# A change to a kernel

A Trainium2 kernel in Tile. Each change is traced through the code before it is run; then its result is given, and at the end why.

## The inputs

From the reference program:

~~~python
D_MODEL = 1024
BATCH = 1
SEQ = 1024
DEPTH = 1
DEC_BATCH = 8
DEC_SEQ = 1
PAST_LEN = 2048
PAGE_SIZE = 128
HEAD_DIM = 64
N_ATTN_HEADS = 16
D_ATTN = N_ATTN_HEADS * HEAD_DIM
DILATED_CONFIGS = ((128, 1), (512, 4), (2048, 16))
MAX_WINDOW = 2048
ATTN_BLOCK = 128
ROPE_THETA = 10000.0
NEG_INF = -1e30
N_SSM_HEADS = 16
SSM_HEAD_DIM = 64
D_SSM = N_SSM_HEADS * SSM_HEAD_DIM
SSM_GROUPS = 4
D_STATE = 128
CONV_WIDTH = 4
D_CONV = D_SSM + 2 * SSM_GROUPS * D_STATE
SSD_CHUNK = 128
D_MIX = D_ATTN + D_SSM
D_IN = 3 * D_ATTN + D_SSM + D_CONV + N_SSM_HEADS
SPLIT_POINTS = [D_ATTN, 2 * D_ATTN, 3 * D_ATTN, 3 * D_ATTN + D_SSM, 3 * D_ATTN + D_SSM + D_CONV]
D_FF = 4 * D_MODEL
N_MOD = 6
EPS = 1e-6
kernel_name = 'hybrid_dilated_attn_ssd_step'
_drawn_inputs = setup_inputs
def setup_inputs(seed: int = 0) -> dict:
    key = jax.random.key(seed)
    ks = jax.random.split(key, 24)
    f32 = jnp.float32
    win_buf = min(MAX_WINDOW, PAST_LEN)
    def nrm(k, shape, scale):
        return jax.random.normal(k, shape, f32) * scale
    dt0 = jnp.exp(jax.random.uniform(ks[12], (DEPTH, N_SSM_HEADS), f32, math.log(1e-3), math.log(1e-1)))
    return {
        'x_prompt': nrm(ks[0], (BATCH, SEQ, D_MODEL), 1.0),
        'x_sample': nrm(ks[1], (DEC_BATCH, DEC_SEQ, D_MODEL), 1.0),
        'c_prompt': nrm(ks[2], (BATCH, D_MODEL), 1.0),
        'c_sample': nrm(ks[3], (DEC_BATCH, D_MODEL), 1.0),
        'cache_k_win': nrm(ks[4], (DEPTH, DEC_BATCH, win_buf, N_ATTN_HEADS, HEAD_DIM), 1.0),
        'cache_v_win': nrm(ks[5], (DEPTH, DEC_BATCH, win_buf, N_ATTN_HEADS, HEAD_DIM), 1.0),
        'state_conv': nrm(ks[6], (DEPTH, DEC_BATCH, CONV_WIDTH - 1, D_CONV), 1.0),
        'state_ssm': nrm(ks[7], (DEPTH, DEC_BATCH, N_SSM_HEADS, SSM_HEAD_DIM, D_STATE), 0.1),
        'w_ada': nrm(ks[8], (DEPTH, D_MODEL, N_MOD * D_MODEL), 0.5 * D_MODEL ** -0.5),
        'b_ada': nrm(ks[9], (DEPTH, N_MOD * D_MODEL), 0.02),
        'w_in': nrm(ks[10], (DEPTH, D_MODEL, D_IN), D_MODEL ** -0.5),
        'conv_w': nrm(ks[11], (DEPTH, CONV_WIDTH, D_CONV), CONV_WIDTH ** -0.5),
        'conv_b': nrm(ks[13], (DEPTH, D_CONV), 0.02),
        'dt_bias': dt0 + jnp.log(-jnp.expm1(-dt0)),
        'a_log': jnp.log(jax.random.uniform(ks[14], (DEPTH, N_SSM_HEADS), f32, 1.0, 16.0)),
        'd_skip': 1.0 + nrm(ks[15], (DEPTH, N_SSM_HEADS), 0.1),
        'g_attn': 1.0 + nrm(ks[16], (DEPTH, D_ATTN), 0.1),
        'g_ssm': 1.0 + nrm(ks[17], (DEPTH, D_SSM), 0.1),
        'w_out': nrm(ks[18], (DEPTH, D_MIX, D_MODEL), D_MIX ** -0.5),
        'w_up': nrm(ks[19], (DEPTH, D_MODEL, D_FF), D_MODEL ** -0.5),
        'w_down': nrm(ks[20], (DEPTH, D_FF, D_MODEL), D_FF ** -0.5),
        'g_final': 1.0 + nrm(ks[21], (D_MODEL,), 0.1),
    }
def setup_inputs(seed=0):
    import zlib
    import numpy as np
    out = dict(_drawn_inputs(seed))
    spreads = {}
    factors = {}
    for name, (base, spread) in spreads.items():
        noise = np.random.default_rng([zlib.crc32(name.encode()), seed]).standard_normal(out[name].shape)
        drawn = base * np.exp(spread * noise) if base else spread * noise
        out[name] = __import__('jax').numpy.asarray(drawn.astype(out[name].dtype))
    for name, factor in factors.items():
        out[name] = (out[name] * factor).astype(out[name].dtype)
    return out
~~~

## The kernel

This version passes the check below. Parts that the changes do not touch are left out, as marked.

~~~python
import math
from contextlib import ExitStack
import numpy as np
import concourse.bass as bass
import concourse.tile as tile
from concourse import mybir
F32 = mybir.dt.float32
F32R = mybir.dt.float32r
AF = mybir.ActivationFunctionType
OP = mybir.AluOpType
PSUM = bass.MemoryType.PSUM
D = 1024
S = 1024
NB = 8
T = S + NB
KT = 8
NCH = ((0, 352), (352, 704), (704, 1032))
# ... lines 18 to 20 left out
class Trunk:
    def __init__(self, tc, I, O):
        self.tc, self.nc, self.I, self.O = tc, tc.nc, I, O
# ... lines 24 to 26 left out
    def pool(self, es, name, bufs=1, space=None, side=None):
        kw = dict(name=name, bufs=bufs, reuse_waits="tile")
        if space is not None:
            kw["space"] = space
        if side is not None:
            kw["side"] = side
        return es.enter_context(self.tc.tile_pool(**kw))
# ... lines 34 to 39 left out
    def split(self, hi, lo, src):
        self.nc.scalar.copy(hi, src)
        self.nc.vector.tensor_tensor(lo, src, f32(hi), op=OP.subtract)
    def background(self, n=1):
        for _ in range(n):
            if self.bg:
                dst, src = self.bg.pop(0)
                self.nc.sync.dma_start(dst, src)
    def mm3(self, ps, lhi, llo, rhi, rlo, first, last):
        mm = self.nc.tensor.matmul
        mm(ps, lhi, rhi, start=first, stop=False)
        mm(ps, lhi, rlo, start=False, stop=False)
        mm(ps, llo, rhi, start=False, stop=last)
    def rstd(self, pool, out, mean, shape, name):
        nc = self.nc
        w = out.shape[-1]
        t = pool.tile(shape, F32, name=name + "_t")
        t = t[..., :w] if w < shape[-1] else t
        p = slice(0, shape[0])
        nc.scalar.activation(out, mean, AF.Ln, bias=self.eps[p], scale=1.0)
        nc.scalar.activation(out, out, AF.Exp, scale=-0.5)
        nc.vector.tensor_tensor(t, out, out, op=OP.mult)
        nc.vector.scalar_tensor_tensor(t, mean, self.eps[p], t, op0=OP.add, op1=OP.mult)
        nc.vector.tensor_scalar(t, t, -0.5, 1.5, op0=OP.mult, op1=OP.add)
        nc.vector.tensor_tensor(out, out, t, op=OP.mult)
    def constants(self, es):
        nc, I = self.nc, self.I
# ... lines 67 to 90 left out
        nc, I = self.nc, self.I
# ... lines 92 to 116 left out
    def start(self, es, hp, vw, acc):
        nc, I = self.nc, self.I
# ... lines 119 to 140 left out
        ss = sb.tile([128, 9], F32, name="ss")
        nc.vector.memset(ss, 1.0)
        rs = sb.tile([128, 9], F32, name="rs")
# ... lines 144 to 157 left out
        vw.prefetch(0)
# ... lines 159 to 165 left out
        def tile_in(t):
            junk = tp.tile([128, D], F32, name="junk", tag="junk", bufs=1)
            nc.scalar.activation(junk, xt[t], AF.Square, scale=1.0 / 32, accum_out=ss[:, scol(t):scol(t) + 1])
# ... lines 169 to 174 left out
        def rows(ts):
            for t in ts:
                nc.tensor.transpose(rb[:, t * 128:(t + 1) * 128], rs[:, scol(t):scol(t) + 1].to_broadcast([128, 128]), self.ident)
        for t in range(4):
            tile_in(t)
        junk = tp.tile([128, D], F32, name="junk", tag="junk", bufs=1)
        nc.scalar.activation(junk[:NB], xs, AF.Square, scale=1.0 / 32, accum_out=ss[:NB, 4:5])
        self.rstd(sb, rs[:, 0:5], ss[:, 0:5], [128, 5], "rs")
# ... lines 183 to 185 left out
        nc.vector.tensor_copy(xT[:, :, S:T], p[:, 0, 0:64].rearrange("p (k c) -> p k c", c=8))
# ... lines 187 to 197 left out
        rows(range(4))
        nc.tensor.transpose(rbs[:, 0:8], rs[:NB, 4:5].to_broadcast([NB, 128]), self.ident[:NB, :NB])
# ... lines 200 to 203 left out
        for _ in ada:
            pass
# ... lines 206 to 212 left out
        def h_cols(a, b):
            pend = []
            W = b - a
            for k in range(KT + 2):
                if k < KT:
# ... lines 218 to 221 left out
                    pend.append(tmp)
# ... lines 223 to 226 left out
        def make_h(t, before):
            if before:
# ... lines 229 to 233 left out
                elif t == 6:
                    self.mod_sample(tp, xT[:, :, S:T], rbs[:, 0:8], 0, self.h_hi[:, :, S:T], self.h_lo[:, :, S:T])
                    nc.scalar.copy(self.hS[:, :, 0:8], f32(self.h_hi[:, :, S:T]))
                    nc.scalar.copy(self.hS[:, :, 32:40], f32(self.h_lo[:, :, S:T]))
# ... lines 238 to 240 left out
            else:
# ... lines 242 to 244 left out
                if t == 1:
                    self.rstd(sb, rs[:, 5:9], ss[:, 5:9], [128, 5], "rs")
                if t == 2:
                    rows(range(4, 8))
# ... lines 249 to 251 left out
    def mod_sample(self, pool, x, rb, blk, hi, lo):
# ... lines 253 to 257 left out
        self.split(hi, lo, ts)
class WStream:
    def __init__(self, K, pool, specs, raw_bufs=2, bufs=3, dma_ahead=2, parts=1, tag="w", bg=0):
        self.K, self.pool, self.specs = K, pool, specs
        self.raw_bufs, self.bufs, self.da, self.parts, self.tag, self.bg = raw_bufs, bufs, dma_ahead, parts, tag, bg
# ... lines 263 to 265 left out
    def prefetch(self, i):
        while self.nd < min(len(self.specs), i + self.da, self.ns + self.raw_bufs):
            shape, loads = self.specs[self.nd]
            t = self.pool.tile(list(shape), F32, name=self.tag + "_raw", tag=self.tag + "_raw", bufs=self.raw_bufs)
            for sl, src in loads:
                self.K.nc.sync.dma_start(t[sl], src)
            self.raw[self.nd] = t
            self.nd += 1
    def step(self, n=1):
        for _ in range(n):
            if self.ns >= min(len(self.specs), self.got + self.bufs):
                return
            i = self.ns
            self.prefetch(i)
            shape = list(self.specs[i][0])
            if self.pos == 0:
                self.out[i] = [self.pool.tile(shape, F32R, name=self.tag + x, tag=self.tag + x, bufs=self.bufs)
                               for x in ("_hi", "_lo")]
            L = shape[1] * shape[2] // self.parts
            sl = slice(self.pos * L, self.pos * L + L)
            flat = lambda t: t.rearrange("p k n -> p (k n)")[:, sl]
            self.K.split(*[flat(t) for t in (*self.out[i], self.raw[i])])
            self.pos += 1
            if self.pos == self.parts:
                self.pos = 0
                self.raw.pop(i)
                self.ns += 1
                self.prefetch(self.ns)
    def split_to(self, n):
        n = min(n, len(self.specs))
        while self.ns < n:
            m = self.ns
            self.step()
            assert (self.ns, self.pos) != (m, 0), "no room"
    def get(self, i):
        self.got = i
        self.split_to(i + 1)
        self.prefetch(self.ns)
        self.K.background(self.bg)
        return self.out.pop(i)
ALL = slice(None)
class Side:
    def __init__(self, gen, rate=1.0):
        self.gen, self.rate, self.debt = gen, rate, 0.0
    def advance(self, cost):
        self.debt += cost * self.rate
        while self.gen is not None and self.debt > 0:
            try:
                self.debt -= next(self.gen)
            except StopIteration:
                self.gen = None
    def finish(self):
        for _ in self.gen or ():
            pass
        self.gen, self.debt = None, 0.0
    def start(self, gen):
        self.finish()
        self.gen = gen
def run(main, *sides, finish=True):
    for cost in main:
        for s in sides:
            s.advance(cost)
    if finish:
        for s in sides:
            s.finish()
def chain(*gens):
    for g in gens:
        yield from g
class InProj:
    def win(self, a, b, k0=0, k1=KT):
        return self.I["w_in"][0].rearrange("(k p) n -> p k n", p=128)[:, k0:k1, a:b]
    def token_gemm(self, acc, tiles, kk, W, consume, consume_s, make_h=None):
        nc = self.nc
        for t in range(9):
# ... lines 340 to 342 left out
            for k in range(KT):
                hi, lo = tiles[k // kk]
                whi, wlo = hi[:, k % kk, :W], lo[:, k % kk, :W]
# ... lines 346 to 364 left out
    def v_stream(self, wp):
        specs = []
        for a, b in self.VCUTS:
            for kq in range(4):
                e = min(b, 1024)
                loads = [((ALL, ALL, slice(0, e - a)), self.win(2048 + a, 2048 + e, 2 * kq, 2 * kq + 2))]
                if b > 1024:
                    loads.append(((ALL, ALL, slice(e - a, b - a)), self.win(6144, 6160, 2 * kq, 2 * kq + 2)))
                specs.append(([128, 2, b - a], loads))
        return WStream(self, wp, specs, raw_bufs=4, bufs=5, dma_ahead=4, tag="vw")
    def proj_v_dt(self, acc, ws, sd, st, make_h):
# ... lines 376 to 378 left out
        for ci, (a, b) in enumerate(self.VCUTS):
            W, e = b - a, min(b, 1024)
            def consume(t, ps):
# ... lines 382 to 386 left out
                if t == 2 or t == 5:
                    ws.split_to(4 * ci + 5)
# ... lines 389 to 391 left out
            tiles = [ws.get(4 * ci + i) for i in range(4)]
            yield from self.token_gemm(acc, tiles, 2, W, consume, consume_s, make_h if ci == 0 else None)
# ... lines 394 to 396 left out
    def proj_qk(self, acc, wp, st):
        nc = self.nc
        seq = [(isq, c) for c in range(4) for isq in (True, False)]
        specs = [([128, KT, 256], [((ALL, ALL, ALL), self.win(c0, c0 + 256))])
                 for c0 in [(0 if isq else 1024) + 256 * c for isq, c in seq]]
        ws = WStream(self, wp, specs, raw_bufs=1, bufs=2, dma_ahead=1, parts=4, tag="cw")
        late = []
        for ci, (isq, c) in enumerate(seq):
            o = 0 if isq else 2
            col = c * 256
            def rope(out, ps, n, cos, sin):
                c = cos.unsqueeze(1).unsqueeze(1).to_broadcast([n, 4, 2, 32])
                s = sin.unsqueeze(1).unsqueeze(1).to_broadcast([n, 4, 2, 32])
                A = st.tile([128, 4, 2, 32], F32, name="rA", tag="rA")
# ... lines 411 to 417 left out
            def consume(t, ps):
# ... lines 419 to 421 left out
                late.append((dst[t * 128:(t + 1) * 128, col:col + 256], r))
                if len(late) > 1:
                    nc.sync.dma_start(*late.pop(0))
                if t % 2:
                    ws.step()
# ... lines 427 to 431 left out
            tiles = [ws.get(ci)]
            yield from self.token_gemm(acc, tiles, KT, 256, consume, consume_s)
            nc.sync.dma_start(*late.pop(0))
        nc.gpsimd.dma_start(self.q_s_d, self.q_s)
        nc.gpsimd.dma_start(self.O["k_win_sample"][:, 2047, :], self.k_s)
    def feat_gemm(self, acc, wt, col, consume):
        hi, lo = wt
        for a, b in NCH:
            ps = acc.tile([128, 512], F32, name="acc", tag="acc")
            for k in range(KT):
                w0, w1 = hi[:, k, col:col + 128], lo[:, k, col:col + 128]
# ... lines 443 to 446 left out
            self.cw.step()
            yield 1750
    def xbc_tile(self, acc, wt, col, ft, pp, out):
# ... lines 450 to 452 left out
        yield from self.feat_gemm(acc, wt, col, lambda a, b, ps: nc.scalar.copy(pre[:, 3 + a:3 + b], ps))
        nc.vector.tensor_scalar(out, pre[:, 0:S], self.vec[:, 48 + ft:49 + ft], self.vec[:, 112 + ft:113 + ft],
                                op0=OP.mult, op1=OP.add)
        for i in range(1, 4):
            j = 48 + 16 * i + ft
            nc.vector.scalar_tensor_tensor(out, pre[:, i:i + S], self.vec[:, j:j + 1], out, op0=OP.mult, op1=OP.add)
        nc.gpsimd.tensor_copy(self.preS[:, ft, :], pre[:, S:S + 11])
    def z_tile(self, acc, wt, col, out):
        yield from self.feat_gemm(acc, wt, col, lambda a, b, ps: self.nc.scalar.copy(out[:, a:b], ps))
class SSD:
# ... lines 463 to 506 left out
    def ssd_chunks(self, g, xc, yT, W, P):
# ... lines 508 to 536 left out
        def stage1b(c):
            cb = cbs[c]
            xdt, xw, Bt, CB = prep[c]
            dec = W.tile([128, 4, 128], F32, name="dec", tag="dec", bufs=2)
            for h in range(4):
                nc.vector.tensor_scalar(dec[:, h], cb[:, h], self.cum[:, c, 4 * g + h:4 * g + h + 1], 0.0,
                                        op0=OP.subtract, op1=OP.min)
            nc.scalar.activation(dec, dec, AF.Exp)
            nc.gpsimd.tensor_tensor(dec, dec, CB.unsqueeze(1).to_broadcast([128, 4, 128]), op=OP.mult)
            if c > 0:
                nc.scalar.activation(cb, cb, AF.Exp)
            prep[c] = (xdt, xw, Bt, dec)
# ... lines 549 to 553 left out
        def stage2(c, hT):
            sl = slice(c * 128, (c + 1) * 128)
            xdt, xw, Bt, G = prep.pop(c)
            Cs = cbs.pop(c)
# ... lines 558 to 603 left out
        hl = W.tile([128, 2, 128], F32, name="hl", tag="dec", bufs=2)
# ... lines 605 to 609 left out
    def ssd_tail(self, g, yT, zs, W, P):
        nc = self.nc
        for hf in range(2):
            sl = slice(512 * hf, 512 * hf + 512)
            sq = []
            for j in range(2):
# ... lines 616 to 618 left out
                sq.append(q)
# ... lines 620 to 632 left out
            for j in range(2):
                k = 136 + 2 * g + j
                nc.vector.scalar_tensor_tensor(yT[j][:, sl], yT[j][:, sl], self.vec[:, k:k + 1], r, op0=OP.mult, op1=OP.mult)
                nc.gpsimd.dma_start(self.yT_d[2 * g + j, :, sl], yT[j][:, sl])
            yield 500
class Sample:
# ... lines 639 to 650 left out
        of = o.rearrange("p r c -> p (r c)")
        nc.sync.dma_start(self.O["conv_prompt"], of[0:3])
        nc.sync.dma_start(self.O["conv_sample"][:, 2, :], of[3:11])
    def sample_ssd(self, sb, misc):
        nc, I = self.nc, self.I
# ... lines 656 to 698 left out
        live = {}
        def load(b):
            st = sb.tile([128, 8, 128], F32, name="stS", tag="stS", bufs=3)
            nc.sync.dma_start(st, I["state_ssm"][0, b].rearrange("(hp a) p n -> (a p) hp n", a=2))
            bb = sb.tile([128, 8, 128], F32, name="bbS", tag="bbS")
            nc.sync.dma_start(bb, bass.AP(tensor=self.bc_d.tensor, offset=self.bc_d.offset + b * 128,
                                          ap=[[0, 128], [NB * 128, 8], [1, 128]]))
            live[b] = st, bb
        load(0)
        yield 4000
        for b in range(NB):
            st, bb = live.pop(b)
# ... lines 711 to 721 left out
            if b + 1 < NB:
                load(b + 1)
# ... lines 724 to 738 left out
        self.rstd(sb, r, mn, [128, 4, NB], "rsS")
# ... lines 740 to 743 left out
    def decode(self, sb, misc):
        nc, I = self.nc, self.I
        rows = (slice(1920, 2048), slice(1536, 2048, 4), slice(0, 2048, 16))
# ... lines 747 to 749 left out
        q_s, k_s = [sb.tile([128, D], F32, name="dkv", tag="dkv", bufs=4)[:NB] for _ in range(2)]
# ... lines 751 to 759 left out
        def fetch(n, src):
            b, c = divmod(n, 3)
            t = sb.tile([128, D], F32, name="dkv", tag="dkv", bufs=4)
            nc.sync.dma_start(t, src[b, rows[c], :])
# ... lines 764 to 772 left out
        for n in range(24):
            b, c = divmod(n, 3)
            pd = kvs.pop(n)
# ... lines 776 to 793 left out
        es = sb.tile([128, 1], F32, name="des")
        nc.scalar.activation(P, p[:, 0:384], AF.Exp, bias=mi[:, 0:1], scale=-1.0, accum_out=l)
        nc.scalar.activation(es, sl, AF.Exp, bias=mi[:, 0:1], scale=-1.0)
        nc.vector.scalar_tensor_tensor(l, es, 3.0, l, op0=OP.mult, op1=OP.add)
        nc.vector.reciprocal(l, l)
        nc.vector.tensor_scalar(P, P, l, None, op0=OP.mult)
        nc.vector.scalar_tensor_tensor(es, es, 3.0, l, op0=OP.mult, op1=OP.mult)
# ... lines 801 to 817 left out
        for b in range(NB):
            nc.vector.tensor_copy(pp[:, :, :, 0:4], PT[:, :, 16 * b:16 * b + 16].rearrange("p c (q h) -> p c q h", q=4))
            p = misc()
            for c in range(3):
# ... lines 822 to 824 left out
                vt = kvs.pop(n)
# ... lines 826 to 856 left out
        self.rstd(sb, r, mn, [128, NB], "drs")
# ... lines 858 to 861 left out
class Attention:
    def attention(self, ld, stk0, ps_t, env):
# ... lines 864 to 867 left out
        A, B = 0, 1
# ... lines 869 to 887 left out
        def prep(j):
# ... lines 889 to 895 left out
            parts = [(n, t0) for n in "qk" for t0 in (0, 4)]
            hls = [halves(*parts[0])]
            yield
            hls.append(halves(*parts[1]))
            yield
            for i, (n, t0) in enumerate(parts):
                for a in range(2):
                    if t0 == 0:
                        stacks[n, a] = stks[j % 2].tile([128, S], F32R, name=n + "s", tag=n + "s", bufs=2)
# ... lines 905 to 908 left out
                    if a == 0 and i + 2 < 4:
                        hls.append(halves(*parts[i + 2]))
                    yield
            out = []
            for a in range(2):
                w = stks[j % 2].tile([128, S], F32R, name="kw", tag="kw", bufs=2)
# ... lines 915 to 917 left out
                out.append((stacks["q", a], ks, w))
            heads[j] = out
        def cols(t, kind, lo, hi):
            if kind == B:
                return t[:, 128 * lo:128 * hi]
            return t.rearrange("p (r t u) -> p t r u", r=4, u=32)[:, lo:hi]
        stats, oTs, done = {}, {}, set()
        def span(u):
            j, kind, i = u
            lo = max(i - 1, 0) if kind == A else i - i % 2
            return lo, i + 1
        Ps, PTs = {}, {}
        def scores(n):
            j, kind, i = u = units[n]
            lo, hi = span(u)
            W = 128 * (hi - lo)
            if i == 0:
                stats[j, kind] = pb.tile([128, 8, 2, 2], F32, name="st", tag="st", bufs=4)
# ... lines 936 to 939 left out
            for a in range(2):
# ... lines 941 to 945 left out
                nc.tensor.matmul(out, q, cols(ks, kind, lo, hi), start=True, stop=False)
                nc.tensor.matmul(out, q, cols(kw, kind, lo, hi), start=False, stop=True)
# ... lines 948 to 950 left out
        def exps(n):
            j, kind, i = u = units[n]
            lo, hi = span(u)
            W = 128 * (hi - lo)
# ... lines 955 to 958 left out
        def transposes(n):
            lo, hi = span(units[n])
            P = Ps.pop(n)
            p = ps_t.tile([128, 2, 2, 128], F32, name="pt", tag="pt")
            for b in range(hi - lo):
# ... lines 964 to 966 left out
            (nc.vector.tensor_copy if n % 3 < 2 else nc.scalar.copy)(PT[:, :hi - lo], p[:, :hi - lo])
            PTs[n] = PT
        ops = {}
        def pv(n):
            j, kind, i = u = units[n]
            lo, hi = span(u)
            PT = PTs.pop(n)
# ... lines 974 to 977 left out
            for b in range(hi - lo):
                for a in range(2):
                    nc.tensor.matmul(o[64 * a:64 * a + 64, i % 4], v[:, lo + b, 64 * a:64 * a + 64], PT[:, b, a],
                                     start=(b == 0), stop=(b == hi - lo - 1))
# ... lines 982 to 989 left out
        def merge(j):
            stB = stats.pop((j, B))
# ... lines 992 to 996 left out
            for _ in range(8):
                yield
            stA = stats.pop((j, A))
# ... lines 1000 to 1006 left out
            nc.scalar.activation(e, e, AF.Exp)
            yield
            nc.vector.tensor_tensor(J[:, :, :, 1], J[:, :, :, 1], e, op=OP.mult)
            nc.vector.tensor_tensor(m, J[:, A, :, 1], J[:, B, :, 1], op=OP.add)
            nc.vector.reciprocal(m, m)
            nc.vector.tensor_tensor(e, e, m.unsqueeze(1).to_broadcast([128, 2, 16]), op=OP.mult)
            while j not in done:
                yield
            oA, oB = oTs.pop((j, A)), oTs.pop((j, B))
            ev = e.rearrange("p k (c a) -> p k c a", a=2)
            for c0 in (0, 4):
                out = o_tok[:, c0:c0 + 4, 128 * j:128 * j + 128].rearrange("p c (a d) -> p c a d", a=2)
                t = pb.tile([128, 4, 2, 64], F32, name="mt", tag="mt", bufs=2)
                for kind, dst in ((A, out), (B, t)):
                    p = ps_t.tile([128, 4, 128], F32, name="pt", tag="pt")
                    for c in range(4):
                        nc.tensor.transpose(p[:, c], (oA, oB)[kind][:, c0 + c], self.ident)
                    nc.vector.tensor_tensor(dst, p.rearrange("p c (a d) -> p c a d", a=2),
                                            ev[:, kind, c0:c0 + 4].unsqueeze(3).to_broadcast([128, 4, 2, 64]), op=OP.mult)
                    yield
                nc.gpsimd.tensor_tensor(out, out, t, op=OP.add)
        units = [(j, kind, i) for j in range(8) for kind in (B, A) for i in range(8)]
        N = len(units)
        load_qk(0)
        load_v(0)
        yield 4000
        for _ in prep(0):
            yield 1500
        load_qk(1)
        yield None
        o_tok, stk1, pb, ps_s, ps_o, mask = env
        stks.append(stk1)
        extra = []
        for n in range(N + LP):
            j, i = divmod(n, 16)
            if n < N:
                if i == 0 and j < 7:
                    extra.append(prep(j + 1))
                if i == 2 and j < 7:
                    load_v(j + 1)
                if i == 14 and j < 6:
                    load_qk(j + 2)
                scores(n)
            if 0 <= n - LE < N:
                exps(n - LE)
            if 0 <= n - LT < N:
                transposes(n - LT)
            if 0 <= n - LP < N:
                pv(n - LP)
                if (n - LP) % 16 == 15:
                    done.add((n - LP) // 16)
            if (n - LE) % 16 == 8 and n < N:
                extra.append(merge(j))
            extra = [g for g in extra if next(g, 1) is None]
            yield 1400
        while extra:
            extra = [g for g in extra if next(g, 1) is None]
            yield 400
class Rest:
    def gated(self, m, a, b, ps, blk):
        nc = self.nc
        e = min(b, S)
        nc.vector.scalar_tensor_tensor(self.x1[:, m, a:e], ps[:, :e - a], self.mod[:, blk, m, 0:1], self.x1[:, m, a:e],
                                       op0=OP.mult, op1=OP.add)
        if b > S:
            t = self.sm.tile([128, NB], F32, name="gs", tag="gs", bufs=3)
            nc.vector.tensor_tensor(t, ps[:, e - a:b - a], self.mod[:, blk, m, 1:9], op=OP.mult)
            nc.vector.tensor_tensor(self.x1[:, m, e:b], self.x1[:, m, e:b], t, op=OP.add)
    def out_half(self, acc, ws, w0, xs, after):
        for m in range(8):
            whi, wlo = ws.get(w0 + m)
            for n, (a, b) in enumerate(NCH):
                hi, lo = xs[n]
                W = b - a
                ps = acc.tile([128, 512], F32, name="acc", tag="acc")
                for k in range(KT):
                    self.mm3(ps[:, :W], whi[:, k], wlo[:, k], hi[:, k, :W], lo[:, k, :W], k == 0, k == KT - 1)
                    if k < KT - 1:
                        yield 430
                self.gated(m, a, b, ps[:, :W], 2)
# ... lines 1087 to 1132 stand in the diff
        aas = []
        def attn_cols(n):
            a, b = NCH[n]
            e = min(b, S)
            hi, lo = pair(n, "a")
            aas.append((hi, lo))
            if b > S:
                self.split(hi[:, :, e - a:b - a], lo[:, :, e - a:b - a], self.aTs)
            for k in range(KT):
                p = tps.tile([128, 512], F32, name="otr", tag="otr")
                c = a
                while c < e:
                    t, p0 = divmod(c, 128)
                    w = min(128 - p0, e - c)
                    nc.tensor.transpose(p[:, c - a:c - a + w], o_tok[p0:p0 + w, t, 128 * k:128 * k + 128],
                                        self.ident[p0:p0 + w, p0:p0 + w])
                    c += w
                g = self.vec[:, 128 + k:129 + k]
                p = p[:, :e - a]
                nc.scalar.activation(hi[:, k, :e - a], p, AF.Copy, scale=g)
                nc.vector.scalar_tensor_tensor(lo[:, k, :e - a], p, g, f32(hi[:, k, :e - a]), op0=OP.mult, op1=OP.subtract)
                yield 430
        cols = Side(None)
        def after_y(m, n):
            if m == 7:
# ... lines 1158 to 1163 stand in the diff
            norm.advance(c)
            cols.advance(c)
        sq = self.sq
        def after_a(m, n):
            a, b = NCH[n]
            if m == 0:
                nc.scalar.activation(sq[:, a:b], self.x1[:, m, a:b], AF.Square, scale=1.0 / 32)
            else:
                t = self.sm.tile([128, 352], F32, name="sq_t", tag="sq_t", bufs=2)
                nc.scalar.activation(t[:, :b - a], self.x1[:, m, a:b], AF.Square, scale=1.0 / 32)
                nc.vector.tensor_tensor(sq[:, a:b], sq[:, a:b], t[:, :b - a], op=OP.add)
        run(self.out_half(acc, ws, 8, aas, after_a), cols)
    def phase_mlp(self, es):
        nc, I = self.nc, self.I
        hp = self.pool(es, "h2p")
        up = self.pool(es, "up", bufs=2)
        st = self.pool(es, "mst", bufs=2)
        rp = self.pool(es, "mr")
        wp = self.pool(es, "mw", side="right")
        acc = self.pool(es, "macc", bufs=6, space=PSUM)
        specs = []
        U = lambda b: ([128, KT, 256], [((ALL, ALL, ALL), I["w_up"][0].rearrange("(k p) n -> p k n", p=128)[:, :, 256 * b:256 * b + 256])])
        Dn = lambda b: ([128, 2, 1024], [((ALL, ALL, ALL), I["w_down"][0].rearrange("(k p) n -> p k n", p=128)[:, 2 * b:2 * b + 2, :])])
        seq = [("u", 0)]
        for b in range(16):
            if b < 15:
                seq.append(("u", b + 1))
            seq.append(("d", b))
        specs = [(U if s == "u" else Dn)(b) for s, b in seq]
        ws = WStream(self, wp, specs, raw_bufs=1, bufs=3, dma_ahead=2, parts=4, tag="mw", bg=2)
        ws.prefetch(0)
        h_hi = hp.tile([128, KT, T], F32R, name="h2_hi")
        h_lo = hp.tile([128, KT, T], F32R, name="h2_lo")
        first = ws.get(0)
        for n, (a, b) in enumerate(NCH):
            W = b - a
            m = acc.tile([128, 512], F32, name="acc", tag="acc")
            nc.tensor.matmul(m[:, :W], self.ones, self.sq[:, a:b], start=True, stop=True)
            r = self.sq[:, a:b]
            self.rstd(rp, r, m[:, :W], [128, 352], "r2")
            e = min(b, S)
            for k in range(KT):
                t = st.tile([128, 352], F32, name="t2", tag="t2")
                nc.vector.scalar_tensor_tensor(t[:, :e - a], self.x1[:, k, a:e], self.mod[:, 4, k, 0:1], r[:, :e - a],
                                               op0=OP.mult, op1=OP.mult)
                nc.scalar.activation(h_hi[:, k, a:e], t[:, :e - a], AF.Identity, bias=self.mod[:, 3, k, 0:1], scale=1.0)
                nc.vector.scalar_tensor_tensor(h_lo[:, k, a:e], t[:, :e - a], self.mod[:, 3, k, 0:1], f32(h_hi[:, k, a:e]),
                                               op0=OP.add, op1=OP.subtract)
            if b > S:
                self.mod_sample(st, self.x1[:, :, S:T], r[:, e - a:W], 3, h_hi[:, :, S:T], h_lo[:, :, S:T])
        us = {}
        def up_block(b, w):
            whi, wlo = w
            u_hi = up.tile([128, 2, T], F32R, name="u_hi", tag="u_hi")
            u_lo = up.tile([128, 2, T], F32R, name="u_lo", tag="u_lo")
            us[b] = (u_hi, u_lo)
            for n, mm in [(n, mm) for n in range(3) for mm in range(2)]:
                a, e = NCH[n]
                W = e - a
                ps = acc.tile([128, 512], F32, name="acc", tag="acc")
                for k in range(KT):
                    c = slice(128 * mm, 128 * mm + 128)
                    self.mm3(ps[:, :W], whi[:, k, c], wlo[:, k, c], h_hi[:, k, a:e], h_lo[:, k, a:e], k == 0, k == KT - 1)
                r = st.tile([128, 352], F32, name="ur", tag="ur")
                nc.scalar.activation(r[:, :W], ps[:, :W], AF.Relu)
                nc.vector.tensor_tensor(r[:, :W], r[:, :W], r[:, :W], op=OP.mult)
                self.split(u_hi[:, mm, a:e], u_lo[:, mm, a:e], r[:, :W])
                ws.step()
        def down_block(b, w, order):
            whi, wlo = w
            u_hi, u_lo = us.pop(b)
            for i, (n, m) in enumerate(order):
                if i % 6 == 3:
                    ws.step()
                a, e = NCH[n]
                ps = acc.tile([128, 512], F32, name="acc", tag="acc")
                for k in range(2):
                    c = slice(128 * m, 128 * m + 128)
                    self.mm3(ps[:, :e - a], whi[:, k, c], wlo[:, k, c], u_hi[:, k, a:e], u_lo[:, k, a:e], k == 0, k == 1)
                self.gated(m, a, e, ps[:, :e - a], 5)
        order = [(n, m) for m in range(8) for n in range(3)]
        for i, (s, b) in enumerate(seq):
            w = first if i == 0 else ws.get(i)
            if s == "u":
                up_block(b, w)
            else:
                down_block(b, w, order if b < 15 else [(n, m) for n in range(3) for m in range(8)])
    def phase_final(self, es):
        nc = self.nc
        st = self.pool(es, "fin", bufs=2)
        ps = self.pool(es, "fps", bufs=3, space=PSUM)
        gb = st.tile([128, D], F32, name="gb", bufs=1)
        nc.sync.dma_start(gb, self.I["g_final"].unsqueeze(0).to_broadcast([128, D]))
        for t in range(9):
            n = 128 if t < 8 else NB
            p = ps.tile([128, KT, 128], F32, name="fp", tag="fp")
            for k in range(KT):
                nc.tensor.transpose(p[:n, k], self.x1[:, k, 128 * t:128 * t + n], self.ident)
            pf = p.rearrange("p k c -> p (k c)")
            o = st.tile([128, D], F32, name="fo", tag="fo", bufs=3)
            ss = st.tile([128, 1], F32, name="fss", tag="fss")
            rs = st.tile([128, 1], F32, name="frs", tag="frs")
            nc.scalar.activation(o[:n], pf[:n], AF.Square, scale=1.0 / 32, accum_out=ss[:n])
            self.rstd(st, rs[:n], ss[:n], [n, 1], "frs")
            nc.vector.scalar_tensor_tensor(o[:n], pf[:n], rs[:n], gb[:n], op0=OP.mult, op1=OP.mult)
            nc.sync.dma_start(self.O["y_prompt"][128 * t:128 * t + 128] if t < 8 else self.O["y_sample"], o[:n])
class Kernel(Trunk, InProj, SSD, Sample, Attention, Rest):
    def setup_background(self):
        for src, dst in ((self.I["cache_k_win"], self.O["k_win_sample"]), (self.I["cache_v_win"], self.O["v_win_sample"])):
            for b in range(NB):
                s = src[0, b].rearrange("t h d -> t (h d)")
                for a in range(0, 2047, 512):
                    e = min(a + 512, 2047)
                    self.bg.append((dst[b, a:e], s[a + 1:e + 1]))
    def emit(self, upto=99):
        tc, nc, I, O = self.tc, self.nc, self.I, self.O
        self.xT_d = tc.dram_tile([128, KT, T], F32, name="xT_d")
        self.yT_d = tc.dram_tile([8, 128, S], F32, name="yT_d")
        self.q_d = tc.dram_tile([S, D], F32, name="q_d")
        self.q_s_d = tc.dram_tile([NB, D], F32, name="q_s_d")
        self.cumT_d = tc.dram_tile([128, 128], F32, name="cumT_d")
        self.st_d = tc.dram_tile([2, S, 4], F32, name="st_d")
        self.bc_d = tc.dram_tile([8, NB, 128], F32, name="bc_d")
        self.slf_d = tc.dram_tile([NB, 16], F32, name="slf_d")
        self.es_d = tc.dram_tile([NB, 16], F32, name="es_d")
        self.setup_background()
        with ExitStack() as top:
            top.enter_context(tc.manual_schedule())
            self.constants(top)
            ef = top.enter_context(ExitStack())
            env = []
            attn = self.phase_in(upto, ef, env)
            if upto < 6:
# ... lines 1297 to 1303 stand in the diff
            xp = self.pool(top, "x1p")
            self.x1 = xp.tile([128, KT, T], F32, name="x1")
            self.sm = self.pool(top, "sm")
            self.sq = xp.tile([128, T], F32, name="sqsum")
            with ExitStack() as es:
                self.phase_out(es, o_tok)
            eo.close()
            if upto < 8:
                return
            with ExitStack() as es:
                self.phase_mlp(es)
            with ExitStack() as es:
# ... lines 1316 to 1322 stand in the diff
        ps_s = self.pool(es, "a_ps", bufs=3, space=PSUM)
        ps_o = self.pool(es, "a_po", bufs=1, space=PSUM)
# ... lines 1325 to 1331 stand in the diff
            hp = self.pool(es, "h", side="right")
            sd = self.pool(es, "sd", side="right")
            self.tri = sd.tile([128, 128], F32, name="tri")
            acc = self.pool(es, "acc", bufs=4, space=PSUM, side="right")
            with ExitStack() as eb:
                wp = self.pool(eb, "vw", side="right")
                vws = self.v_stream(wp)
                make_h, aw, asb, st = self.start(eb, hp, vws, acc)
                nc.sync.dma_start(self.tri, I["k_tri"])
                aps = self.pool(eb, "ada_ps", space=PSUM)
                def ada():
                    self.ada_load(aw, 8)
                    self.ada_load(aw, 9)
                    for r in (1, 2):
                        yield from self.ada_round(aw, asb, aps, r, 2, 24)
                run(self.proj_v_dt(acc, vws, sd, st, make_h), Side(ada(), 0.18))
            el = es.enter_context(ExitStack())
            P = self.pool(el, "ssd_ps", space=PSUM)
            if upto < 2:
                return
            sd2 = self.pool(el, "sd2")
            W = self.pool(el, "ssd_w")
            zp = self.pool(el, "zp", bufs=2)
            xcp = [None, self.pool(el, "xc1")]
            yTs = [W.tile([128, S], F32, name=f"yT{j}", bufs=1) for j in range(2)]
            ec = es.enter_context(ExitStack())
            xcp[0] = self.pool(ec, "xc0")
            pp = self.pool(ec, "pre", bufs=2)
            wp = self.pool(ec, "cw", side="right")
            fts = lambda g: [2 * g, 2 * g + 1, 8 + g, 12 + g]
            order = [4096 + 128 * ft for ft in fts(0)]
            for g in range(4):
                if g < 3:
                    order += [4096 + 128 * ft for ft in fts(g + 1)]
                order += [3072 + 128 * (2 * g + j) for j in range(2)]
            specs = [([128, KT, 128], [((ALL, ALL, ALL), self.win(c, c + 128))]) for c in order]
            ws = WStream(self, wp, specs, raw_bufs=2, bufs=3, dma_ahead=2, parts=2, tag="cw")
            self.cw = ws
            wi = [0]
            xcs, zss = {}, {}
            def nextw():
                wi[0] += 1
                return ws.get(wi[0] - 1)
            def xbc(g):
                pool = xcp[g % 2]
                xc = [pool.tile([128, S], F32, name=f"xc{i}", tag=f"xc{i}", bufs=1) for i in range(4)]
                for i, ft in enumerate(fts(g)):
                    yield from self.xbc_tile(acc, nextw(), 0, ft, pp, xc[i])
                for i in range(4):
                    nc.scalar.activation(xc[i], xc[i], AF.Silu)
                xcs[g] = xc
            def zz(g):
                z = [zp.tile([128, T], F32, name=f"z{j}", tag=f"z{j}") for j in range(2)]
                for j in range(2):
                    yield from self.z_tile(acc, nextw(), 0, z[j])
                for j in range(2):
                    nc.scalar.activation(z[j], z[j], AF.Silu)
                    nc.gpsimd.tensor_copy(self.zS[:, 2 * g + j, :], z[j][:, S:T])
                zss[g] = z
            def ssd(g):
                if g:
                    yield 1500
                    yield from self.ssd_tail(g - 1, yTs, zss[g - 1], W, P)
                yield from self.ssd_chunks(g, xcs[g], yTs, W, P)
            def rest():
                yield from ssd(3)
                yield from self.ssd_tail(3, yTs, zss[3], W, P)
                el.close()
                self.rope_eng = nc.vector
                ps_m = self.pool(ef, "misc", bufs=1, space=PSUM)
                misc = lambda: ps_m.tile([128, 512], F32, name="misc", tag="misc")
                ps_t = self.pool(ef, "a_pt", bufs=3, space=PSUM)
                with ExitStack() as e:
                    sb = self.pool(e, "s_ssd")
                    yield from self.conv_out(sb, misc)
                    yield from self.sample_ssd(sb, misc)
                ld = self.pool(ef, "a_ld")
                stk = self.pool(ef, "a_stk0")
                attn.append(self.attention(ld, stk, ps_t, env))
                while (c := next(attn[0])) is not None:
                    yield c
            attn = []
            with ExitStack() as e2:
                sb = self.pool(e2, "set_sb")
                run(xbc(0), Side(self.ssd_setup(sd2, sb, P)))
            for g in range(3):
                run(chain(xbc(g + 1), zz(g)), Side(ssd(g)))
            side = Side(rest())
            self.rope_eng = nc.gpsimd
            run(zz(3), side, finish=False)
            ec.close()
            with ExitStack() as ed:
                st = self.pool(ed, "rope", bufs=3, side="right")
                wp = self.pool(ed, "qkw", side="right")
# ... lines 1426 to 1431 left out
                run(self.proj_qk(acc, wp, st), side)
            return attn[0]
def constants():
# ... lines 1435 to 1448 left out
    c, s = tab(np.arange(S))
# ... lines 1450 to 1461 left out
_INS = ["x_prompt", "x_sample", "c_prompt", "c_sample", "cache_k_win", "cache_v_win", "state_conv", "state_ssm", "w_ada",
        "b_ada", "w_in", "conv_w", "conv_b", "dt_bias", "a_log", "d_skip", "g_attn", "g_ssm", "w_out", "w_up", "w_down",
# ... lines 1464 to 1479 left out
    I = {n: nc.dram_tensor("in_" + n, a.shape, mybir.dt.from_np(a.dtype), kind="ExternalInput").ap() for n, a in arrays.items()}
# ... lines 1481 to 1483 left out
def kernel(**inputs):
    import concourse.bacc as _bacc
    from concourse.bass_utils import run_bass_kernel_spmd as _run
# ... lines 1487 to 1491 left out
    return tuple(r.results[0]["out_" + n] for n, _ in _OUTS)
~~~

## The check

Each version is built for the chip and then run in the instruction-level simulator with its race detector on. The run must end, and the outputs must be finite and agree with the reference within bounds. A version can fail by a data race, a semaphore race, a deadlock, NaN or inf, wrong values, a read of memory that it has not written, or a refusal by the build. The simulator fills memory that was never written with NaN and refuses most reads of bytes that still belong to an earlier tile. Tile gives a tile its slot at its first write; tiles of one tag take their slots in the order in which the code first writes them, while other ready work may be reordered; a deadlock over slots is found when the kernel is built.

## Change 1, to the kernel above

~~~diff
--- before.py
+++ after.py
@@ -1087,46 +1087,60 @@
                 after(m, n)
                 ws.step()
                 yield 430
+    def out_prefetch(self, es):
+        wp = self.pool(es, "ow", side="right")
+        st = self.pool(es, "yt", bufs=4, side="right")
+        rows = lambda m, k0: self.I["w_out"][0].rearrange("(k p) n -> p k n", p=128)[:, k0:k0 + 8, 128 * m:128 * m + 128]
+        specs = [([128, KT, 128], [((ALL, ALL, ALL), rows(m, k0))]) for k0 in (8, 0) for m in range(8)]
+        ws = WStream(self, wp, specs, raw_bufs=2, bufs=2, dma_ahead=2, parts=2, tag="ow")
+        def load(n, k):
+            a, b = NCH[n]
+            e = min(b, S)
+            yt = st.tile([128, 2, 352], F32, name="yt", tag="yt")
+            self.nc.sync.dma_start(yt[:, :, :e - a], self.yT_d[k:k + 2, :, a:e].rearrange("k p s -> p k s"))
+            return yt
+        self.out_pre = ws, st, load, [load(0, k) for k in range(0, KT, 2)]
+        ws.prefetch(0)
+        yield 20000
+        ws.step(2)
     def phase_out(self, es, o_tok):
         nc = self.nc
         hl = self.pool(es, "mixp")
-        st = self.pool(es, "mixst", bufs=2)
         dec = self.pool(es, "s_dec")
-        wp = self.pool(es, "ow", side="right")
+        ws, st, load, first = self.out_pre
         acc = self.pool(es, "oacc", bufs=4, space=PSUM)
         tps = self.pool(es, "otp", bufs=3, space=PSUM)
         ps_m = self.pool(es, "om", bufs=1, space=PSUM)
         misc = lambda: ps_m.tile([128, 512], F32, name="misc", tag="misc")
-        rows = lambda m, k0: self.I["w_out"][0].rearrange("(k p) n -> p k n", p=128)[:, k0:k0 + 8, 128 * m:128 * m + 128]
-        specs = [([128, KT, 128], [((ALL, ALL, ALL), rows(m, k0))]) for k0 in (8, 0) for m in range(8)]
-        ws = WStream(self, wp, specs, raw_bufs=2, bufs=2, dma_ahead=2, parts=2, tag="ow")
-        ws.prefetch(0)
         pair = lambda n, c: [hl.tile([128, KT, 352], F32R, name=f"{c}_{x}{n}", tag=f"m_{x}{n}") for x in ("hi", "lo")]
         ys = []
-        for n, (a, b) in enumerate(NCH):
+        def y_cols(n):
+            a, b = NCH[n]
+            e = min(b, S)
             hi, lo = pair(n, "y")
-            e = min(b, S)
+            ys.append((hi, lo))
             for k in range(0, KT, 2):
-                yt = st.tile([128, 2, 352], F32, name="yt", tag="yt", bufs=3)
-                nc.sync.dma_start(yt[:, :, :e - a], self.yT_d[k:k + 2, :, a:e].rearrange("k p s -> p k s"))
+                yt = first.pop(0)
                 self.split(hi[:, k:k + 2, :e - a], lo[:, k:k + 2, :e - a], yt[:, :, :e - a])
+                if n < 2:
+                    first.append(load(n + 1, k))
+                yield 800
             if b > S:
                 self.split(hi[:, :, e - a:b - a], lo[:, :, e - a:b - a], self.yTs)
-            ys.append((hi, lo))
             for m in range(8):
                 if m * 3 // 8 == n:
                     nc.sync.dma_start(self.x1[:, m], self.xT_d[:, m])
         def attn_norm():
-            ss = st.tile([128, 8, 2], F32, name="a_ss", bufs=1)
-            rs = st.tile([128, 8], F32, name="a_rs", bufs=1)
+            ss = dec.tile([128, 8, 2], F32, name="a_ss", bufs=1)
+            rs = dec.tile([128, 8], F32, name="a_rs", bufs=1)
             for t in range(8):
                 for h in range(2):
-                    junk = st.tile([128, 704], F32, name="a_j", tag="yt", bufs=3)[:, :512]
+                    junk = st.tile([128, 704], F32, name="a_j", tag="yt")[:, :512]
                     nc.scalar.activation(junk, o_tok[:, t, 512 * h:512 * h + 512], AF.Square, scale=1.0 / 32,
                                          accum_out=ss[:, t, h:h + 1])
                 yield 3000
             nc.vector.tensor_tensor(ss[:, :, 0], ss[:, :, 0], ss[:, :, 1], op=OP.add)
-            self.rstd(st, rs, ss[:, :, 0], [128, 8], "a_rs")
+            self.rstd(dec, rs, ss[:, :, 0], [128, 8], "a_rs")
             for t in range(8):
                 nc.vector.tensor_scalar(o_tok[:, t], o_tok[:, t], rs[:, t:t + 1], None, op0=OP.mult)
                 yield 2000
@@ -1158,6 +1172,9 @@
                 if n == 2:
                     deco.finish()
                 cols.start(attn_cols(n))
+        for _ in y_cols(0):
+            pass
+        cols.start(chain(y_cols(1), y_cols(2)))
         deco, norm = Side(self.decode(dec, misc)), Side(attn_norm())
         for c in self.out_half(acc, ws, 0, ys, after_y):
             deco.advance(c)
@@ -1297,7 +1314,7 @@
                 return
             eo = top.enter_context(ExitStack())
             o_tok = self.pool(eo, "o_tok", side="right").tile([128, 8, D], F32, name="o_tok")
-            self.phase_attn(o_tok, ef, env, attn)
+            self.phase_attn(o_tok, ef, env, attn, eo)
             ef.close()
             if upto < 7:
                 return
@@ -1316,7 +1333,7 @@
                 self.phase_final(es)
             while self.bg:
                 self.background()
-    def phase_attn(self, o_tok, es, env, attn):
+    def phase_attn(self, o_tok, es, env, attn, eo):
         nc = self.nc
         stk = self.pool(es, "a_stk1")
         pb = self.pool(es, "a_pb")
@@ -1325,7 +1342,10 @@
         mask = pb.tile([128, 2, 256], F32, name="mask", bufs=1)
         nc.sync.dma_start(mask, self.I["k_mask"])
         env.extend((o_tok, stk, pb, ps_s, ps_o, mask))
-        run(attn)
+        def later():
+            yield 120 * 1400
+            yield from self.out_prefetch(eo)
+        run(attn, Side(later()))
     def phase_in(self, upto, ef, env):
         nc, I = self.nc, self.I
         with ExitStack() as es:
~~~

### Trace

1. The diff, in order.
- Hunk 1a: new `out_prefetch(es)` opens pools `ow` (bufs=1) and `yt` (bufs=4) on the right side. It builds the `w_out` WStream, loads four `yt` tiles for n=0, prefetches, yields 20000, then does `ws.step(2)`.
- Hunk 1b: `phase_out` drops `mixst` and takes `ws, st, load, first` from `self.out_pre`. The y loop becomes generator `y_cols(n)`, which reloads ahead. `attn_norm` keeps `a_ss`, `a_rs` and the rstd temporary in `dec`, and its junk stays on tag `yt`, now with 4 slots.
- Hunk 2: `y_cols(0)` is drained, then `cols.start(chain(y_cols(1), y_cols(2)))`.
- Hunks 3 and 4: `phase_attn` receives `eo`.
- Hunk 5: `run(attn, Side(later()))`, with a first yield of 168000.

2. Does `out_prefetch` always run before `phase_out`? Attention yields 1400 per n. The first advance takes the 168000 yield. The 121st gives 169400 > 168000 and enters `out_prefetch`, and N + LP is at least 128. The remainder comes at a later advance or in `s.finish()`. `self.out_pre` is therefore set, and `ws.step(2)` has run by the end of `run`.

3. WStream counts. `prefetch(0)`: `nd < min(16, 2, 0+2)`, two raws in two slots. `step(2)` does both parts of spec 0, so `ns`=1. The inner `prefetch(1)` then writes a third raw, after raw 0 has had its last reader. The initial `got` is not printed; for either -1 or 0 the limit `got + 2` exceeds `ns`=0. `get(0)` finds `ns`=1 and pops the pair. No stall here.

4. Pool order. `ow` and `yt` stand above `o_tok` on the right, all in `eo`. `ef.close()` touches the left. `eo.close()` comes after `phase_out` and unwinds `yt`, `ow`, `o_tok`. The last users of `ws` and `st` are inside `phase_out`. The nesting is sound.

5. Space. Attention gains 2*4096 + 4*4096 + 4*2816 = 35840 bytes per partition. The tiles of `a_ld` and much of `a_pb` and the constants are left out, so the total cannot be formed. In `phase_out` the growth is about 11264 - 8448 = 2816 bytes, plus a few small tiles moved to `dec`. This remains a residual risk of a refusal.

6. Data of the early loads. `load(0, k)` reads `yT_d[k:k+2, :, 0:352]`. The writer is `nc.gpsimd.dma_start(self.yT_d[...])` in `ssd_tail`, traced before attention, and the DRAM tile is tracked. The Trainium skill's DMA page says that a queue does not order a dependent DMA and that only the completion semaphore does. Tile generates that wait from the dependency on `yT_d`.

7. Does `ys[1]` exist, and is it fully written, before matmuls read it? Each (m, n) gives 8 yields of 430. `y_cols(1)` steps at cumulative costs above 0, 800, 1600, 2400, that is at yields 1, 2, 4, 6. At yield 8 (3440 > 3200) it ends and `y_cols(2)` begins, appending `ys[2]`. n=1 starts after yield 8, so all of `ys[1]` is traced. `y_cols(2)` makes its pieces at yields 8, 10, 12, 14, and at yield 15 (6450 > 6400) writes the `yTs` tail. n=2 starts after yield 16. Both are in time.

8. x1 loads: `m * 3 // 8 == n` gives m=0,1,2 in `y_cols(0)`, m=3,4,5 at yield 8, m=6,7 at yield 15. `gated` for m=3 comes after 72 yields. Every m is loaded before its read.

9. Slots of tag `yt` in `y_cols(0)`. The four n=0 tiles hold slots 0 to 3. For k=0: `first.pop(0)`, split, then `load(1, 0)` takes the slot that the split has just freed. The same follows for k=2, 4, 6. At the end all four slots hold n=1 tiles. Their only readers are the splits in `y_cols(1)`, not traced yet.

10. Who next writes a tile of this tag? At the first yield of `out_half` the order is `deco.advance(c)`, `norm.advance(c)`, `cols.advance(c)`. `norm.advance(430)` enters `attn_norm` with debt above 0. It traces two junk tiles `st.tile([128, 704], F32, name="a_j", tag="yt")`, each first written by `nc.scalar.activation(junk, ...)`. Only after this does `cols.advance` trace the split of `yt(1,0)`, and with it the scalar copy that reads it.

11. Is a slot free for the first junk tile? It is the ninth tile of the tag. Slots: 4; tiles live: `yt(1,0)`, `yt(1,2)`, `yt(1,4)`, `yt(1,6)`. The junk activation must wait for the release of `yt(1,0)`. That release needs `nc.scalar.copy(hi, src)` and the vector subtract of `self.split`. The copy stands behind the junk activation on the same ScalarE stream. The Trainium skill's PSUM page gives the ScalarE queue as strict FIFO, so a waiting activation blocks that copy. The cycle is: junk waits for the copy, the copy waits behind junk.

12. Could the scheduler move the split ahead? Ready work may be reordered in general, but this kernel is emitted inside `tc.manual_schedule()`, whose exact behaviour is not printed. The surrounding code relies on code order: `step` returns when `self.ns >= min(len(self.specs), self.got + self.bufs)`, and `split_to` asserts "no room". Such guards keep a tile from being written before the readers of its slot have been traced. If order is kept, the cycle is certain.

13. Did the former code have this cycle? There every `yt` tile was split directly after its load, before `attn_norm` started, so a junk tile only waited on earlier readers. The preloading of n=1 across the start of `norm` is what is new. The fourth slot does not help, since four tiles are kept loaded.

14. Remaining places. Junk has 704 columns, the same 2816 bytes as `yt`. `cols.start(attn_cols(0))` comes at m=7, long after the y chain is exhausted. The `m_hi{n}` slots pass to the a tiles after the last y matmul of n, as before. The moved `dec` tiles are ordinary SBUF operands of ScalarE and VectorE.

15. Weighing. Counts, names, list order and pool nesting hold. Space in attention is unproven. The decisive place is tag `yt`: four unread tiles fill four slots when a scalar write asks for a fifth, with the freeing scalar read behind it. Forecast: a deadlock over slots, reported when the kernel is built. The doubt left is reordering under the manual schedule, or a refusal for space before it.

Verdict before the run: it deadlocks (chance of passing: 9 in 100).

### Result

The version deadlocked.

~~~text
DeadlockException: Deadlock detected!
Tile a_j_11602 (needed by I-11603, InstActivation from kernel.py::1139) is waiting for a slot of tag 'yt' of pool 'yt' (bufs=4); all of that tag's slots are held by yt_11569, yt_11573, yt_11577, yt_11581.
If the tiles on a line above must be live at the same time, raise bufs= for their tag or give some of them another tag.
  line 1510, in kernel: build(nc, arrays)
  line 1502, in build: with tile.TileContext(nc) as tc:
~~~

## Trying a fix

Step 11 found this: `a_j_11602` is its first junk tile, I-11603 the Square activation, and `yt_11569`, `yt_11573`, `yt_11577`, `yt_11581` its four n=1 tiles under `bufs=4`. Junk must leave tag `yt`; the `otr` slots are unused until `attn_cols`.

~~~diff
--- before.py
+++ after.py
@@ -1136,5 +1136,5 @@
             for t in range(8):
                 for h in range(2):
-                    junk = st.tile([128, 704], F32, name="a_j", tag="yt")[:, :512]
+                    junk = tps.tile([128, 512], F32, name="a_j", tag="otr")
                     nc.scalar.activation(junk, o_tok[:, t, 512 * h:512 * h + 512], AF.Square, scale=1.0 / 32,
                                          accum_out=ss[:, t, h:h + 1])
~~~

Junk no longer asks for a `yt` slot, and nobody reads it, so its `otr` slot frees after the activation. Shape and tag match `otr`: SBUF does not grow and PSUM stays at 4+3+1 banks. ScalarE may write fp32 to PSUM, and `accum_out` stays in SBUF. The `yt` chain then recycles each slot after its split. Remaining risks are a hidden space refusal or a second deadlock in left-out code; passing is likely. Chance of passing: 82 in 100.

The patched version passed the check.

The pass confirms that junk in tag `otr` closes the slot deadlock and that the check finds no second fault behind it, in the simulator only, as the patched version was not run on a chip. The patch cures the fault and keeps the early loads and the fourth `yt` slot. It gives up little: the first `attn_cols` tiles share slots with junk. That junk "must leave" tag `yt` was too strong: `attn_norm` could also start only once the y chain has split its tiles, which was not run; the message also offers a larger `bufs=`, at 2816 bytes per partition for each added slot, but whether attention has room for one was not checked.

## Why change 1 failed

Tile's rule decides the case: a tile takes its slot at its first write, so with all slots held that write must not be one that the reads freeing the slot have to wait for, through engine order or through data. Here, in the order kept, it stands before one of those reads, the copy of `self.split`, on ScalarE. Before the change each `yt` tile was split right after its load, so no unread tile of the tag was left when `attn_norm` began. ScalarE may write fp32 to PSUM, by the Trainium skill's PSUM page.

On a chip. The build stops while the instructions are being ordered, so no program exists and nothing reaches a chip.

The trace in hindsight. The forecast was right, and steps 9 to 11 decided it. Step 5 adds the small tiles moved to `dec` to the growth in `phase_out`, but they come out of `mixst`, which the change removes, so they add nothing to the total. The result settles step 12's doubt: the manual schedule did not move the split ahead, which had been inferred from guards such as "no room". Step 5's space doubt, resting on left-out tiles, is settled by the pass of the patched version, since it keeps both pools and adds no SBUF.

To carry over. When a change loads tiles ahead and keeps them unread, count the live tiles per tag at each point where another generator takes a tile of that tag, and where no slot is free, check that the reads freeing one do not have to wait for that taker's first write, whether behind it on the same engine or through other instructions. A first write that comes earlier in the code, on an engine that those reads do not depend on, only waits.
